# A change to a kernel

A Trainium2 kernel in Tile. Each change is traced through the code before it is run; then its result is given, and at the end why.

## The inputs

From the reference program:

~~~python
D_MODEL = 2048
BATCH = 1
SEQ = 128
DEPTH = 4
DEC_BATCH = 1
DEC_SEQ = 256
PAST_LEN = 128
GRID_W = 64
N_MIXERS = 3
HEAD_DIM = 128
EPS = 1e-6
NEG_INF = -1e30
ROPE_THETA = 10000.0
WIN_HEADS = D_MODEL // HEAD_DIM
WIN_KV_HEADS = WIN_HEADS // 4
WIN_WIDTH = WIN_HEADS * HEAD_DIM
WIN_KV_WIDTH = WIN_KV_HEADS * HEAD_DIM
WINDOW = 128
BLOCK = 128
NAT_HEADS = D_MODEL // HEAD_DIM
NAT_WIDTH = NAT_HEADS * HEAD_DIM
NAT_ROWS = 8
NAT_COLS = 16
NAT_QCOLS = 16
NAT_KCOLS = NAT_QCOLS + NAT_COLS
GMLP_WIDTH = 2 * D_MODEL
GMLP_GROUPS = 16
CHUNK = 128
kernel_name = 'hybrid_diffusion_prefix_step'
_drawn_inputs = setup_inputs
def setup_inputs(seed: int = 0) -> dict:
    key = jax.random.key(seed)
    ks = iter(jax.random.split(key, 32))
    nrm = lambda shape: jax.random.normal(next(ks), shape, jnp.float32)
    n_win, n_nat, n_gm = _n_of_kind(0), _n_of_kind(1), _n_of_kind(2)
    d = D_MODEL
    return {
        'x_prompt': nrm((BATCH, SEQ, d)),
        'x_sample': nrm((DEC_BATCH, DEC_SEQ, d)),
        'cache_win_k': nrm((DEC_BATCH, n_win, PAST_LEN, WIN_KV_HEADS, HEAD_DIM)),
        'cache_win_v': nrm((DEC_BATCH, n_win, PAST_LEN, WIN_KV_HEADS, HEAD_DIM)),
        'cache_nat_k': nrm((DEC_BATCH, n_nat, PAST_LEN, NAT_HEADS, HEAD_DIM)),
        'cache_nat_v': nrm((DEC_BATCH, n_nat, PAST_LEN, NAT_HEADS, HEAD_DIM)),
        'c': nrm((DEC_BATCH, d)),
        'c_ctx': nrm((d,)),
        'norm_g': 1.0 + 0.02 * nrm((DEPTH, d)),
        'w_ada': nrm((DEPTH, d, 3 * d)) * (0.2 * d ** -0.5),
        'b_ada': 0.02 * nrm((DEPTH, 3 * d)),
        'win_w_in': nrm((n_win, d, 2 * WIN_WIDTH + 2 * WIN_KV_WIDTH)) * d ** -0.5,
        'win_q_norm': 1.0 + 0.02 * nrm((n_win, HEAD_DIM)),
        'win_k_norm': 1.0 + 0.02 * nrm((n_win, HEAD_DIM)),
        'win_sink': nrm((n_win, WIN_HEADS)),
        'win_w_out': nrm((n_win, WIN_WIDTH, d)) * WIN_WIDTH ** -0.5,
        'nat_w_in': nrm((n_nat, d, 4 * NAT_WIDTH)) * d ** -0.5,
        'nat_q_norm': 1.0 + 0.02 * nrm((n_nat, HEAD_DIM)),
        'nat_k_norm': 1.0 + 0.02 * nrm((n_nat, HEAD_DIM)),
        'nat_rel_bias': 0.5 * nrm((n_nat, NAT_HEADS, 2 * NAT_ROWS - 1, 2 * NAT_COLS - 1)),
        'nat_w_out': nrm((n_nat, NAT_WIDTH, d)) * NAT_WIDTH ** -0.5,
        'gmlp_w_in': nrm((n_gm, d, 3 * GMLP_WIDTH)) * d ** -0.5,
        'gmlp_ln_g': 1.0 + 0.02 * nrm((n_gm, GMLP_WIDTH)),
        'gmlp_ln_b': 0.02 * nrm((n_gm, GMLP_WIDTH)),
        'gmlp_w_s': nrm((n_gm, GMLP_GROUPS, CHUNK, CHUNK)) * CHUNK ** -0.5,
        'gmlp_b_s': 1.0 + 0.02 * nrm((n_gm, GMLP_GROUPS, CHUNK)),
        'gmlp_w_out': nrm((n_gm, GMLP_WIDTH, d)) * GMLP_WIDTH ** -0.5,
    }
def setup_inputs(seed=0):
    import zlib
    import numpy as np
    out = dict(_drawn_inputs(seed))
    spreads = {}
    factors = {'cache_win_k': 8.0,
     'cache_win_v': 8.0,
     'cache_nat_k': 8.0,
     'cache_nat_v': 8.0,
     'norm_g': 2.816,
     'win_q_norm': 8.0,
     'win_k_norm': 2.699,
     'win_sink': 64.0,
     'win_w_out': 3.019,
     'nat_q_norm': 8.0,
     'nat_k_norm': 2.992,
     'nat_rel_bias': 8.0,
     'nat_w_out': 4.09,
     'gmlp_ln_g': 8.0,
     'gmlp_ln_b': 8.0,
     'gmlp_b_s': 8.0}
    for name, (base, spread) in spreads.items():
        noise = np.random.default_rng([zlib.crc32(name.encode()), seed]).standard_normal(out[name].shape)
        drawn = base * np.exp(spread * noise) if base else spread * noise
        out[name] = __import__('jax').numpy.asarray(drawn.astype(out[name].dtype))
    for name, factor in factors.items():
        out[name] = (out[name] * factor).astype(out[name].dtype)
    return out
~~~

## The kernel

This version passes the check below. Parts that the changes do not touch are left out, as marked.

~~~python
from itertools import chain
import concourse.bass as bass
import concourse.tile as tile
from concourse import mybir
from concourse.masks import make_identity
F32 = mybir.dt.float32
F32R = mybir.dt.float32r
BF16 = mybir.dt.bfloat16
AF = mybir.ActivationFunctionType
ALU = mybir.AluOpType
AX = mybir.AxisListType
P = 128
T = 384
D = 2048
EPS = 1e-6
NEG = -1e30
NR, NH, NL = 4, 3, 3
ADA_SLACK = 1.2
HEAD_GAP = (3, 4, 4, 3)
WO_AT = (5, 10)
MAIN_CP = (2, 3)
R_AT = (1, 3, 5, 6, 8, 9, 11, 12)
TAIL = 2
PE_ADA = {1: (4, 5, 6, 7), 2: (6, 7), 3: (6, 7)}
CUT = (4, 7, 10)
RD, PD = 5, 2
NPAIR, NXP = 9, 4
def _bcast(ap, axis, n):
    a = [list(x) for x in ap.ap]
    a.insert(axis, [0, n])
    return bass.AP(ap.tensor, ap.offset, a)
class _Eng:
    def __init__(self, rec, name):
        self._r, self._n = rec, name
    def __getattr__(self, op):
        def f(*a, **k):
            self._r.ops.append((self._n, op, a, k))
        return f
class Rec:
    def __init__(self, nc):
        self.real, self.ops = nc, []
        for e in ("tensor", "vector", "scalar", "gpsimd", "sync"):
            setattr(self, e, _Eng(self, e))
    def emit(self):
        for e, op, a, k in self.ops:
            getattr(getattr(self.real, e), op)(*a, **k)
class Net:
    def __init__(self, tc, pool, psum, dram, a):
        self.tc, self.nc, self.a = tc, Rec(tc.nc), a
        self.pe_t = self.dve_t = self.act_t = self.slot_t = 0.0
        self.lr = {}
        def t(name, cols, dt=F32):
            return pool.tile([P, cols], dt, name=name, tag=name)
        self.pool, self.seq = pool, 0
        self.hH, self.hL = t("hH", 16 * T, F32R), t("hL", 16 * T, F32R)
        self.pm, self.px = list(range(NPAIR)), []
        self.xt = [None] * NXP
        self.raw = [t(f"raw{i}", 1024) for i in range(NR)]
        self.H = [t(f"H{i}", 1024, F32R) for i in range(NH)]
        self.L = [t(f"L{i}", 1024, F32R) for i in range(NL)]
        self.araw = [None, None]
        self.cbc = t("cbc", 2048)
        self.qT = t("qT", 2 * T, F32R)
        self.aux = t("aux", 1536)
        self.junk = t("junk", 1024, BF16)
        self.ident = t("ident", P)
        self.identR = t("identR", P, F32R)
        self.ones = t("ones", P)
        self.mask = t("mask", 256, F32R)
        self.sel = t("sel", 4)
        self.spad = t("spad", 64)
        self.sT = t("sT", 32)
        self.normg = t("normg", 64)
        self.bada = t("bada", 192)
        self.sink = t("sink", 32)
        self.gk, self.gq = t("gk", P), t("gq", P)
        self.ada = [t(f"ada{i}", 96) for i in range(2)]
        self.accA = t("accA", 32)
        self.Av = [t(f"Av{i}", 32) for i in range(2)]
        self.st = [t(f"st{i}", 12) for i in range(6)]
        self.st_i = 0
        self.sm = [t(f"sm{i}", 24) for i in range(2)]
        self.cqs = [t(f"cq{i}", 12) for i in range(4)]
        self.c12 = t("c12", 12)
        self.bn = t("bn", 3 * 8 * 6)
        self.mv = t("mv", 6)
        self.bk = [psum.tile([P, 512], F32, name=f"bk{i}", tag=f"bk{i}") for i in range(8)]
        self.srow = dram.tile([2, D], F32, name="srow", tag="srow")
        self.xs = dram.tile([P, 16 * T], F32, name="xs", tag="xs")
        self.misc = []
        self.headq, self.heads, self.head_gap = [], [], 99
        self.heads_done = 0
        self.convq, self.conv_limit, self.conv_done, self.burst = [], 0, 0, 1
        self.ada_half, self.ada_wait, self.ada_hold = -1, 0, False
        self.units, self.uw, self.ua, self.ur, self.nd, self.pos = [], 0, 0, 0, 0, 0
        self.r_done = self.r_bank = None
    @staticmethod
    def _n(ap):
        n = 1
        for s in ap.shape[1:]:
            n *= s
        return n
    def dma(self, out, in_):
        self.nc.sync.dma_start(out, in_)
    def _v(self, cost):
        self.dve_t = max(self.dve_t, self.slot_t) + cost
    def mm(self, out, lhsT, rhs, start, stop, **kw):
        self.pe_t += max(self._n(rhs) * (4 if rhs.dtype == F32 else 1), 128) / 2400 + 0.003
        self.nc.tensor.matmul(out, lhsT, rhs, start=start, stop=stop, **kw)
    def mm3(self, out, aH, aL, bH, bL, start, stop):
        self.mm(out, aH, bH, start, False)
        self.mm(out, aH, bL, False, False)
        self.mm(out, aL, bH, False, stop)
    def trR(self, out, in_):
        self.pe_t += 0.057
        self.nc.tensor.transpose(out.bitcast(F32R), in_, self.identR)
    def vtt(self, out, in0, in1, op):
        self._v(self._n(out) / 960 + 0.07)
        self.nc.vector.tensor_tensor(out=out, in0=in0, in1=in1, op=op)
    def vts(self, out, in0, s1, s2, op0, op1=None):
        self._v(self._n(out) / 1920 + 0.13)
        if op1 is None:
            self.nc.vector.tensor_scalar(out=out, in0=in0, scalar1=s1, scalar2=None, op0=op0)
        else:
            self.nc.vector.tensor_scalar(out=out, in0=in0, scalar1=s1, scalar2=s2, op0=op0, op1=op1)
    def vstt(self, out, in0, s, in1, op0, op1):
        self._v(self._n(out) / 960 + 0.13)
        self.nc.vector.scalar_tensor_tensor(out=out, in0=in0, scalar=s, in1=in1, op0=op0, op1=op1)
    def vttr(self, out, in0, in1, op0, op1, scalar, acc):
        self._v(self._n(out) / 960 + 0.13)
        self.nc.vector.tensor_tensor_reduce(out=out, in0=in0, in1=in1, op0=op0, op1=op1, scale=1.0,
                                            scalar=scalar, accum_out=acc)
    def vcopy(self, out, in_):
        self._v(self._n(out) / 960 + 0.07)
        self.nc.vector.tensor_copy(out, in_)
    def vmax(self, out, in_):
        self._v(self._n(in_) / 960 + 0.07)
        self.nc.vector.tensor_reduce(out=out, in_=in_, op=ALU.max, axis=AX.X)
    def act(self, out, in_, f=AF.Copy, **kw):
        self.act_t = max(self.act_t, self.slot_t) + self._n(in_) / 1190 + (0.25 if kw else 0.1)
        self.nc.scalar.activation(out, in_, f, **kw)
    def ev(self, out, in_):
        if self.act_t <= self.dve_t:
            self.act(out, in_)
        else:
            self.vcopy(out, in_)
    def split(self, h, l, src):
        self.act(h, src)
        self.vtt(l, src, h.bitcast(F32), ALU.subtract)
    def pow(self, out, in_):
        n = self._n(out)
        self.nc.gpsimd.tensor_tensor(out=out, in0=in_, in1=self.c12[:, :n], op=ALU.pow)
    def new(self, tag, cols, dt=F32):
        self.seq += 1
        return self.pool.tile([P, cols], dt, name=f"{tag}_{self.seq}", tag=tag)
    def palloc(self, pref="m", dt=F32):
        for p in ((self.px, self.pm) if pref == "x" else (self.pm, self.px)):
            if p:
                i = p.pop(0)
                return i, self.new(f"pair{i}", 1536, dt)
        raise RuntimeError("no pair free")
    def prel(self, pr):
        i = pr[0]
        (self.pm if i < NPAIR else self.px).append(i)
    def scratch(self):
        a, b, c, d = (self.new(n, 896) for n in ("Pt", "PH", "PTH", "PLT"))
        self.S, self.rbc = d[:, :T], d[:, T:2 * T]
        self.sqs, self.diag = (b[:, :T], c[:, 512:896]), b[:, T:2 * T]
        self.htmp = [a[:, :T], a[:, T:2 * T], b[:, :T]]
        self.arow = c[:, :256]
    def xc(self, b):
        return self.xt[b // 4][:, b % 4 * T:(b % 4 + 1) * T]
    def stat(self):
        self.st_i = (self.st_i + 1) % len(self.st)
        return self.st[self.st_i]
    def gbank(self):
        self.g_i = (self.g_i + 1) % len(self.gl)
        if self.gl[self.g_i] == self.r_bank:
            self.g_i = (self.g_i + 1) % len(self.gl)
        return self.bk[self.gl[self.g_i]]
    def abank(self):
        self.a_i = (self.a_i + 1) % len(self.al)
        return self.bk[self.al[self.a_i]]
    def banks(self, g, a):
        self.gl, self.al, self.g_i, self.a_i = g, a, -1, -1
    def start_stream(self, units):
        self.units = units
        self.idx, cnt = [], {"w": 0, "a": 0}
        for k, _ in units:
            k = "a" if k == "a" else "w"
            self.idx.append(cnt[k])
            cnt[k] += 1
        self.at = {q: [i for i, (k, _) in enumerate(units) if k == q] for q in "war"}
        self.freed, self.a_used = [False] * cnt["w"], 0
        self.at_a, self.a_last = {}, {}
        self.prepped = 0
    def a_place(self, n):
        if n < 64:
            n = n % 12
            return (f"pair{n}", 1536) if n < 8 else (("araw0", "araw1", "ck", "cv")[n - 8], 1024)
        n %= 11
        return (f"pair{n}", 1536) if n < 9 else (("ck", "cv")[n - 9], 1024)
    def slot(self, i):
        return self.at_a[i][:, :1024] if self.units[i][0] == "a" else self.raw[self.idx[i] % NR]
    def dma_upto(self, n):
        while self.nd <= n and self.nd < len(self.units):
            k, m = self.units[self.nd][0], self.idx[self.nd]
            if k != "a" and m >= NR and not self.freed[m - NR]:
                break
            if k == "a":
                tag, cols = self.a_place(m)
                if self.a_last.get(tag, -1) >= self.a_used:
                    break
                self.a_last[tag] = m
                self.at_a[self.nd] = self.new(tag, cols)
            self.dma(self.slot(self.nd), self.units[self.nd][1])
            self.nd += 1
    def prep(self, upto):
        while self.prepped <= upto and self.prepped < len(self.at["w"]):
            j = self.at["w"][self.prepped]
            if self.nd <= j:
                self.dma_upto(j)
            if self.nd <= j:
                return
            w = self.prepped
            self.split(self.H[w % NH], self.L[w % NL], self.slot(j))
            self.lr[w] = self.dve_t
            self.freed[self.idx[j]] = True
            self.prepped += 1
    def ahead(self, w):
        ws = self.at["w"]
        self.dma_upto(ws[min(w + RD, len(ws) - 1)])
    def take(self, pd=PD):
        w = self.uw
        self.uw += 1
        self.pos = self.at["w"][w] + 1
        self.slot_t = self.pe_t
        self.ahead(w)
        self.prep(w + pd)
        assert self.prepped > w
        self.ahead(w)
        self.pe_t = max(self.pe_t, self.lr[w])
        return self.H[w % NH], self.L[w % NL]
    def take_raw(self, k):
        n = self.ua if k == "a" else self.ur
        i = self.at[k][n]
        self.ahead(self.prepped - 1)
        self.dma_upto(i)
        assert self.nd > i
        if k == "a":
            self.ua += 1
        else:
            self.ur += 1
        return i, self.slot(i)
    def raw_done(self, i):
        if self.units[i][0] == "a":
            self.a_used += 1
        else:
            self.freed[self.idx[i]] = True
    def bg(self):
        self.step_r()
        self.step_heads()
        if max(self.dve_t, self.act_t) < self.pe_t + 2:
            self.step_misc()
        self.step_conv()
        self.step_ada()
    def step_misc(self):
        for g in list(self.misc):
            try:
                next(g)
            except StopIteration:
                self.misc.remove(g)
    def spawn(self, g):
        try:
            next(g)
        except StopIteration:
            return
        self.misc.append(g)
    def step_heads(self):
        self.head_gap += 1
        for g in list(self.heads):
            try:
                next(g)
            except StopIteration:
                self.heads.remove(g)
                self.heads_done += 1
        if self.headq and self.head_gap >= HEAD_GAP[self.ada_layer] and self.headq[0][0]():
            g = self.headq.pop(0)[1]()
            next(g)
            self.heads.append(g)
            self.head_gap = 0
    def step_conv(self, burst=0):
        n, burst = 0, burst or self.burst
        while self.convq and n < burst and self.conv_done < self.conv_limit:
            ready, src = self.convq[0]
            if not ready():
                return
            self.convq.pop(0)
            c = self.conv_done % 16
            self.split(self.hH[:, c * T:(c + 1) * T], self.hL[:, c * T:(c + 1) * T], src())
            self.conv_done += 1
            n += 1
    def force(self, what, cond):
        n = 0
        while not cond():
            n += 1
            assert n < 400, what
            self.step_heads()
            self.step_misc()
            if what == "conv":
                self.step_conv(8)
    @staticmethod
    def dve_chunks(l):
        return 16 - 2 * len(PE_ADA[l]) - (2 * len(MAIN_CP) if l == 1 else 0)
    def ada_plan(self):
        self.aseq = []
        segs = [(0, 2)] + [(l, p) for l in (1, 2, 3) for p in range(3)]
        for s, (l, p) in enumerate(segs):
            if p == 2:
                nbs = [32 + c for c in range(16)]
            else:
                nbs = [part * 16 + c for c in range(8 * p, 8 * p + 8) for part in range(2) if c < self.dve_chunks(l)]
            for n, half in enumerate((0, 1) if s % 2 == 0 else (1, 0)):
                self.aseq += [(l, p, nb, i, half, n) for i, nb in enumerate(nbs)]
        self.ada_at = self.ada_dma = 0
    def ada_fetch(self):
        while self.ada_dma < min(self.ada_at + 2, len(self.aseq)):
            l, _, nb, _, half, _ = self.aseq[self.ada_dma]
            self.araw[self.ada_dma % 2] = self.new(f"araw{self.ada_dma % 2}", 1024)
            self.dma(self.araw[self.ada_dma % 2], self.a["w_adaT"][l, nb, half])
            self.ada_dma += 1
    def ada_one(self):
        l, p, nb, i, half, second = self.aseq[self.ada_at]
        if half != self.ada_half:
            self.ada_half = half
            for cond in range(2):
                self.dma(self.cbc[:, cond * 1024:(cond + 1) * 1024],
                         self.srow[cond:cond + 1, half * 1024:(half + 1) * 1024].to_broadcast([P, 1024]))
            self.ada_wait = 1
            return
        r = self.araw[self.ada_at % 2]
        for cond in range(2):
# ... lines 343 to 345 left out
            else:
                init, out = self.bada[:, l * 48 + nb:l * 48 + nb + 1], acc
            self.vttr(self.junk, r, self.cbc[:, cond * 1024:(cond + 1) * 1024], ALU.mult, ALU.add, init, out)
        self.ada_at += 1
    def step_ada(self):
        if self.ada_at >= len(self.aseq) or self.ada_hold:
            return
        self.ada_fetch()
        if self.ada_wait > 0:
            self.ada_wait -= 1
            return
        l, p = self.aseq[self.ada_at][:2]
        if l > self.ada_layer + 1 or (self.ada_layer == 0 and (l, p) == (1, 2)):
            return
        if self.dve_t + 2.4 <= self.pe_t + ADA_SLACK:
            self.ada_one()
    def ada_need(self, l, p):
        while self.ada_at < len(self.aseq) and self.aseq[self.ada_at][:2] <= (l, p):
            self.ada_fetch()
            self.ada_one()
    def mod(self, l, p, cond, c):
        col = cond * 48 + p * 16 + c
        return self.ada[l % 2][:, col:col + 1]
    def make_A(self, l, c0=0, n=16):
        ada = self.ada[l % 2].rearrange("p (c m) -> p c m", c=2)
        av = self.Av[l % 2].rearrange("p (c m) -> p c m", c=2)
        g = _bcast(self.normg[:, l * 16 + c0:l * 16 + c0 + n], 1, 2)
        self.vstt(av[:, :, c0:c0 + n], ada[:, :, 16 + c0:16 + c0 + n], 1.0, g, ALU.add, ALU.mult)
    def setup(self):
        nc, a = self.nc, self.a
        self.scratch()
        craw, th = self.arow[:, :32], self.arow[:, 32:64]
        self.dma(craw, a["cT"])
        for i in range(NXP):
            self.xt[i] = self.new(f"pair{NPAIR + i}", 1536)
            self.dma(self.xt[i], a["xT"][:, i * 1536:(i + 1) * 1536])
        self.dma_upto(10)
        nc.scalar.dma_start(self.sel, a["sel"])
        self.act(th, craw, AF.Tanh, scale=0.5)
        make_identity(nc.real, self.ident)
        nc.vector.memset(self.ones, 1.0)
        nc.vector.memset(self.c12, -0.5)
        self.vstt(th, th, 1.0, craw, ALU.add, ALU.mult)
        self.vts(self.sT, th, 0.5, None, ALU.mult)
        self.pad_s()
        nc.scalar.dma_start(self.normg, a["normg"])
        nc.scalar.dma_start(self.bada, a["bada"])
    def pad_s(self):
        self.nc.vector.memset(self.spad, 0.0)
        self.vcopy(self.spad.rearrange("p (k m) -> p k m", m=32)[:, :, 0:2],
                   self.sT[:, :4].rearrange("p (k m) -> p k m", m=2))
    def setup2(self, step):
        crow, rtmp = self.cbc, self.aux
        if step == 0:
            self.dma(crow[0:2, :], self.a["crow"])
            self.dma(self.sink, bass.AP(self.a["sink"].tensor, 0, [[0, P], [1, 32]]))
            self.act(self.identR, self.ident)
        elif step < 3:
            r = crow[0:2, (step - 1) * 1024:step * 1024]
            self.act(rtmp[0:2, :1024], r, AF.Tanh, scale=0.5)
            self.vstt(rtmp[0:2, :1024], rtmp[0:2, :1024], 1.0, r, ALU.add, ALU.mult)
            self.vts(r, rtmp[0:2, :1024], 0.5, None, ALU.mult)
        elif step == 3:
            self.dma(self.srow, crow[0:2, :])
    def ssq(self, b, last):
        if b == 0:
            self.act(self.S, self.xc(b), AF.Square)
        else:
            self.sq = self.sqs[b % 2]
            self.act(self.sq, self.xc(b), AF.Square)
            if not last:
                self.vtt(self.S, self.S, self.sq, ALU.add)
    def rstd1(self, bank):
        st, st2 = self.stat(), self.stat()
        for n, src in enumerate((self.S, self.sq)):
            for t in range(3):
                self.mm(bank[:, t:t + 1], src[:, t * P:(t + 1) * P], self.ones[:, 0:1], n + t == 0, n + t == 3,
                        skip_group_check=True)
        self.vts(st[:, :3], bank[:, :3], 1.0 / D, EPS, ALU.mult, ALU.add)
        self.pow(st2[:, :3], st[:, :3])
        self.rst = st2
    def rstd2(self, bank):
        for t in range(3):
            d = self.diag[:, t * P:(t + 1) * P]
            self.vts(d, self.ident, self.rst[:, t:t + 1], None, ALU.mult)
            self.mm(bank[:, t * P:(t + 1) * P], self.ones, d, t == 0, t == 2, skip_group_check=True)
        self.act(self.rbc, bank[:, :T])
        self.rbank = bank
    def h_step(self, l, c, p):
        if c is not None:
            tmp = self.htmp[c % 3]
            self.vtt(tmp, self.xc(c), self.rbc if c > 1 else self.rbank[:, :T], ALU.mult)
            av = self.Av[l % 2]
            parts = [(lo, hi, av[:, k * 16 + c:k * 16 + c + 1], self.mod(l, 0, k, c)) for k, lo, hi in ((0, 0, P), (1, P, T))]
            if c % 2 == 0:
                for lo, hi, s, b in parts:
                    self.vts(tmp[:, lo:hi], tmp[:, lo:hi], s, b, ALU.mult, ALU.add)
        if p is not None:
            h = self.hH[:, p * T:(p + 1) * T]
            self.act(h, self.htmp[p % 3])
        if c is not None and c % 2:
            for lo, hi, s, b in parts:
                self.act(tmp[:, lo:hi], tmp[:, lo:hi], AF.Identity, scale=s, bias=b)
        if p is not None:
            self.vtt(self.hL[:, p * T:(p + 1) * T], self.htmp[p % 3], h.bitcast(F32), ALU.subtract)
    def h_ahead(self, l, load=None):
        self.ada_hold = True
        def step(c):
            if c == 8 and self.dve_chunks(l) > 8:
                self.ada_need(l, 1)
                self.make_A(l, 8, self.dve_chunks(l) - 8)
            if c <= 16:
                self.h_step(l, c if c < 16 else None, c - 1 if c else None)
        for c in range(3):
            step(c)
        def pre(j):
            if j in (1, 3):
                self.outs(j // 2)
            if j == 3 and load:
                load()
            step(2 * j + 3)
            step(2 * j + 4)
            if j == 6:
                self.ada_hold = False
            if j == 7:
                self.px = list(range(NPAIR, NPAIR + NXP))
        return pre
    def a_unit(self, bank, H, L, c0, start, stop):
        for j in range(8):
            c = c0 + j
            hh, hl = self.hH[:, c * T:(c + 1) * T], self.hL[:, c * T:(c + 1) * T]
            w = slice(j * P, (j + 1) * P)
            self.mm(bank[:, :T], H[:, w], hh, start and j == 0, False)
            self.mm(bank[:, :T], H[:, w], hl, False, False)
            self.mm(bank[:, :T], L[:, w], hh, False, stop and j == 7)
    def b_unit(self, bk3, H, L, k):
        for j in range(2):
            c = 2 * k + j
            w = slice(j * 512, (j + 1) * 512)
            for t in range(3):
                o = c * T + t * P
                self.mm3(bk3[t], self.hH[:, o:o + P], self.hL[:, o:o + P], H[:, w], L[:, w], c == 0, c == 15)
    def a_blocks(self, n, last=False):
        banks = [self.gbank() for _ in range(n)]
        for p in range(2):
            for i in range(n):
                H, L = self.take()
                self.a_unit(banks[i], H, L, p * 8, p == 0, p == 1)
                if p == 0:
                    if last and i == n - 1:
                        self.conv_limit, self.burst = 8, 4
                    self.bg()
                else:
                    yield banks[i]
    def b_block(self, pre=None):
        bk3 = [self.gbank() for _ in range(3)]
        for k in range(8):
            H, L = self.take()
            if pre:
                pre(k)
            self.b_unit(bk3, H, L, k)
            if k < 7:
                self.bg()
        return bk3
    def x_load(self, l, b):
        i = NPAIR + b // 4
        if b % 4 == 0:
            self.force("xpair", lambda: i in self.px)
            self.px.remove(i)
            self.xt[b // 4] = self.new(f"pair{i}", 1536)
        src = self.a["xT"] if l == 0 else self.xs
        self.dma(self.xc(b), src[:, b * T:(b + 1) * T])
    def w_out(self, l, parts, pairs):
        last = l == 3
        lag = []
        def store(b):
            self.dma((self.a["y"] if last else self.xs)[:, b * T:(b + 1) * T], self.xc(b))
        def flush():
            for b in lag:
                if b < 15 or last:
                    store(b)
                if not last:
                    self.ssq(b, b == 15)
            lag.clear()
        banks = self.bk[4:6]
        def units(n0, n1):
            for n in range(n0, n1):
                c, u = divmod(n, 8)
                self.pe_ada_unit(banks[c], u, *self.take_raw("a"))
                if n == 7:
                    self.act(self.arow, banks[0][:, :256])
        for b in range(3):
            self.x_load(l, b)
        for p in range(parts):
            self.force("conv", lambda: self.conv_done >= 8 * p + 8)
            self.burst = 1
            if p == parts - 1:
                for i in pairs:
                    self.prel(i)
                assert len(self.pm) == NPAIR, self.pm
                self.scratch()
            for b in range(16):
                H, L = self.take()
                if p == 0 and b < 13:
                    self.x_load(l, b + 3)
                flush()
                bank = self.gbank()
                self.a_unit(bank, H, L, (p % 2) * 8, True, True)
                for cond, lo, hi in ((0, 0, P), (1, P, T)):
                    xs = self.xc(b)[:, lo:hi]
                    self.vstt(xs, bank[:, lo:hi], self.mod(l, 2, cond, b), xs, ALU.mult, ALU.add)
                if p == parts - 1:
                    lag.append(b)
                if p == parts - 1 and b >= 12:
                    self.ada_hold = True
                if b < 15 or p < parts - 1:
                    self.bg()
                if p == parts - 1 and not last:
                    if b == 14:
                        units(0, CUT[0])
                    for n, cp in enumerate(PE_ADA[l + 1][:-2]):
                        if b == WO_AT[n]:
                            self.pe_ada_mm(self.bk[5])
                        elif b == WO_AT[n] + 1:
                            self.pe_ada_out(l + 1, cp, self.bk[5])
            self.conv_limit = max(self.conv_limit, 8 * p + 24)
        flush()
        if not last:
# ... lines 574 to 579 left out
            def outs(c):
                self.pe_ada_out(l + 1, PE_ADA[l + 1][c - 2], banks[c])
                if c == 0:
                    self.act(self.arow, banks[1][:, :256])
            self.outs = outs
    def squares(self, pr, st, lo, hi):
        for i in range(lo, hi):
            self.act(self.junk[:, :P], pr[:, i * P:(i + 1) * P], AF.Square, accum_out=st[:, i:i + 1])
    def rope(self, X, C, S):
        ti = self.palloc("x")
        tmp = ti[1][:, :512]
        xv = X.rearrange("p (h a b f) -> p h a b f", h=4, a=2, b=2)
        tv = tmp.rearrange("p (h a b f) -> p h a b f", h=4, a=2, b=2)
        sv = S.rearrange("p (a b f) -> p a b f", a=2, b=2)
        for b in range(2):
            self.vtt(tv[:, :, :, b, :], xv[:, :, :, 1 - b, :], _bcast(sv[:, :, b, :], 1, 4), ALU.mult)
        x3 = X.rearrange("p (h d) -> p h d", h=4)
        self.vtt(x3, x3, _bcast(C, 1, 4), ALU.mult)
        self.vtt(X, X, tmp, ALU.add)
        self.prel(ti)
    def evac3(self, bk3, pr):
        for t in range(3):
            self.act(pr[:, t * 512:(t + 1) * 512], bk3[t])
    def k_gen(self, kind, li, grp, pi):
# ... lines 604 to 613 left out
        for t in range(3):
# ... lines 615 to 618 left out
            else:
                X = pr[:, t * 512:(t + 1) * 512]
# ... lines 621 to 631 left out
        hi, lo = self.palloc("x", F32R), self.palloc("x", F32R)
# ... lines 633 to 667 left out
        lo, hi, ri = self.palloc("m", F32R), self.palloc("m", F32R), self.palloc("x")
# ... lines 669 to 673 left out
        def gen():
            self.split(H[:, :512], L[:, :512], raw)
            grp["v"] = (hi, lo)
            yield
            dst = self.a["new_nat_v"] if kind == "nat" else self.a["new_win_v"][li]
            n = grp["n"] * 512 if kind == "nat" else 0
            self.dma(dst[:, n:n + 512], raw)
            self.prel(ri)
# ... lines 682 to 702 left out
        hi, lo = self.palloc("x", F32R), self.palloc("x" if grp["n"] < 3 else "m", F32R)
# ... lines 704 to 760 left out
        for t, lo, hi, src in seg:
# ... lines 762 to 774 left out
        for t, lo, hi, _ in seg:
# ... lines 776 to 792 left out
        bank = self.abank()
# ... lines 794 to 807 left out
    def bias_load(self, h):
        rb = self.a["relb"]
        bt = self.aux[:, (h % 2) * 768:(h % 2) * 768 + 768].rearrange("p (t k) -> p t k", t=2)
        for t in range(2):
            for r in range(2):
                rq = 2 * t + r
                self.dma(bt[64 * r:64 * r + 64, t, :256], rb[h, :, (7 - rq) * 64:(11 - rq) * 64])
    def z_blocks(self, h, n=1, last=False):
        for bank in self.a_blocks(n, last):
            if h % 4 == 0:
                self.zp.append(self.palloc())
            z = self.zz(h)
            self.act(z, bank[:, :T], AF.Tanh, scale=0.5)
            self.vstt(z, z, 1.0, bank[:, :T], ALU.add, ALU.mult)
            h += 1
            self.zdone = h
            self.bg()
    def zz(self, h):
        return self.zp[h // 4][1][:, (h % 4) * T:(h % 4 + 1) * T]
# ... lines 827 to 862 left out
    def tables(self, kind):
        t = self.tb[1]
        self.act(self.mask, t[:, 512:768])
        if kind == "win":
            for i in range(4):
                v = self.aux[:, i * 256:(i + 1) * 256].rearrange("p (t d) -> p t d", t=2)
                self.vtt(v, v, _bcast(t[:, i * P:(i + 1) * P], 1, 2), ALU.mult)
        self.prel(self.tb)
    def attn_layer(self, l, kind, li):
# ... lines 872 to 874 left out
        def kb(bk3, grp):
            pi = self.palloc("x")
            self.evac3(bk3, pi[1])
            self.spawn(self.k_gen(kind, li, grp, pi))
        def qb(bk3, grp):
            self.px.sort()
            pi = self.palloc("x")
            self.evac3(bk3, pi[1])
            self.spawn(self.q_gen(kind, li, grp, pi))
        def queue(grp, kvg):
            for i in range(4):
                h = grp["n"] * 4 + i
                def ready(h=h):
                    ok = "q" in grp and "k" in kvg and "v" in kvg and self.zdone >= h + (l == 3)
                    if ok and "cache" not in kvg:
                        if "asked" not in kvg and self.heads_done == h:
                            kvg["asked"] = True
                            self.spawn(self.cache_gen(kind, li if kind == "win" else h // 4, kvg))
                        return False
                    return ok
                self.headq.append((ready, lambda h=h: self.head(kind, li, h, grp, kvg, self.zz)))
        def load():
            self.tables_load(kind, li)
        grps = [{"n": g, "cq": self.cqs[g]} for g in range(4)]
# ... lines 899 to 955 left out
        def loads(nb):
            self.dma(lng, bass.AP(a["lng"].tensor, nb * 512, [[0, P], [1, 512]]))
            self.dma(lnb, bass.AP(a["lnb"].tensor, nb * 512, [[0, P], [1, 512]]))
        def loads2(nb):
            self.dma(wsb, a["wsT"][:, nb * 256:(nb + 1) * 256])
            self.dma(bsb, bass.AP(a["bs"].tensor, nb * 256, [[0, P], [1, 256]]))
# ... lines 962 to 978 left out
        def norm_gen(nb):
            pr = vp[nb][1]
            for t in range(3):
                v = pr[:, t * 512:(t + 1) * 512]
                self.vts(v, v, self.mv[:, 2 * t:2 * t + 1], st2[:, t:t + 1], ALU.subtract, ALU.mult)
                self.vtt(v, v, lng, ALU.mult)
                self.vtt(v, v, lnb, ALU.add)
                yield
            if nb < 7:
                loads(nb + 1)
# ... lines 989 to 1033 left out
    def pe_ada_unit(self, bank, u, i, r):
        pad = self.spad.rearrange("p (k m) -> p k m", k=2)
        for j in range(2):
            kc = 2 * u + j
            w = self.sT[:, 2 * kc:2 * kc + 2] if u else pad[:, j, :]
            for part in range(2):
                g = 2 * j + part
                self.pe_t -= 0.32
                self.mm(bank[32 * g:32 * g + (2 if u else 32), :256], w, r[:, j * 512 + part * 256:j * 512 + part * 256 + 256],
                        u == 0, u == 7, tile_position=(0, 32 * g))
        self.raw_done(i)
    def pe_ada_mm(self, bank, between=None):
        for u in range(8):
            self.pe_ada_unit(bank, u, *self.take_raw("a"))
            if between:
                between(u)
        self.act(self.arow, bank[:, :256])
    def pe_ada_out(self, l, cp, small):
        for k in range(2):
            self.mm(small[:, 256 + k * 4:260 + k * 4], self.arow[:, k * P:(k + 1) * P], self.sel, True, True)
        out = self.ada[l % 2].rearrange("p (c a k) -> p c a k", c=2, a=3)[:, :, 0:2, 2 * cp:2 * cp + 2]
        bb = self.bada[:, l * 48:l * 48 + 48].rearrange("p (a k) -> p a k", a=3)[:, 0:2, 2 * cp:2 * cp + 2]
        for cond in range(2):
            self.vtt(out[:, cond], small[:, 256:264].rearrange("p (k a c) -> p c a k", c=2, a=2)[:, cond], bb, ALU.add)
        self.make_A(l, 2 * cp, 2)
# ... lines 1059 to 1077 left out
    def startup(self):
        kb, vb, sb = self.bk[0:3], self.bk[3:6], self.bk[6:8]
# ... lines 1080 to 1083 left out
        def groups(cp):
            for bk3 in (kb, vb):
                H, L = self.take(0)
                for j in range(2):
                    c = 2 * cp + j
                    w = slice(j * 512, (j + 1) * 512)
                    for t in range(3):
                        o = c * T + t * P
                        self.mm3(bk3[t], self.hH[:, o:o + P], self.hL[:, o:o + P], H[:, w], L[:, w], c == 0, c == 15)
                        yield
        def gate(cp, banks):
            H, L = self.take(0)
# ... lines 1096 to 1108 left out
        def steps(it, n=16):
            for _ in range(n):
                next(it, None)
# ... lines 1112 to 1157 left out
    def gate_gen(self):
        for h in range(4):
            z, pi = self.zz(h), self.palloc("x")
            th = pi[1][:, :T]
            self.act(th, z, AF.Tanh, scale=0.5)
            self.vstt(z, th, 1.0, z, ALU.add, ALU.mult)
            self.prel(pi)
            self.zdone = h + 1
            yield
    def plan(self):
        a, u = self.a, []
        self.r_cps, late, ends = list(MAIN_CP), [], []
# ... lines 1170 to 1185 left out
        for l in range(4):
            if l in (0, 3):
                li = l // 3
                B = lambda nb: [a["win_B"][li, nb, k] for k in range(8)]
# ... lines 1190 to 1211 left out
            elif l == 1:
                B = lambda nb: [a["nat_B"][nb, k] for k in range(8)]
# ... lines 1214 to 1226 left out
        for end, t in reversed(list(zip(ends, late))):
# ... lines 1228 to 1245 left out
def _tileA(w):
    k, n = w.shape
    return w.reshape(k // 1024, 8, P, n // P, P).transpose(0, 3, 2, 1, 4).reshape(k // 1024, n // P, P, 1024)
def _tileB(w):
    k, n = w.shape
    return w.reshape(k // 256, 2, P, n // 512, 512).transpose(3, 0, 2, 1, 4).reshape(n // 512, k // 256, P, 1024)
def _arrays(inp):
# ... lines 1253 to 1284 left out
    C = np.stack([cos, cos], axis=2).reshape(2, P, P)
    S = np.stack([-sin, sin], axis=2).reshape(2, P, P)
# ... lines 1287 to 1317 left out
_OUTS = {"y": (P, 16 * T), "new_win_k": (2, P, 512), "new_win_v": (2, P, 512),
         "new_nat_k": (P, 2048), "new_nat_v": (P, 2048)}
def build(shapes):
    import concourse.bacc as bacc
    nc = bacc.Bacc("TRN2", target_bir_lowering=False, num_devices=1, dynamic_dma_scratch_size=1024)
    a = {}
    for n, s in shapes.items():
        a[n] = nc.dram_tensor("i_" + n, s, F32, kind="ExternalInput").ap()
    for n, s in _OUTS.items():
        a[n] = nc.dram_tensor("o_" + n, s, F32, kind="ExternalOutput").ap()
    with tile.TileContext(nc) as tc:
        with tc.tile_pool(name="sb", bufs=1) as pool, \
                tc.tile_pool(name="ps", bufs=1, space=bass.MemoryType.PSUM) as psum, \
                tc.tile_pool(name="dr", bufs=1, space=bass.MemoryType.DRAM) as dram, \
                tc.manual_schedule():
            net = Net(tc, pool, psum, dram, a)
            net.run()
            net.nc.emit()
    return nc, net
def kernel(**inputs):
    from concourse.bass_utils import run_bass_kernel_spmd
    arrays = _arrays(inputs)
    nc, _ = build({n: v.shape for n, v in arrays.items()})
    r = run_bass_kernel_spmd(nc, [{"i_" + n: v for n, v in arrays.items()}], core_ids=[0]).results[0]
    y = r["o_y"].reshape(P, 16, T).transpose(1, 0, 2).reshape(D, T).T
    return (y[None, :P].copy(), y[None, P:].copy(),
            r["o_new_win_k"].transpose(0, 1, 2).reshape(1, 2, P, 4, P),
            r["o_new_win_v"].reshape(1, 2, P, 4, P),
            r["o_new_nat_k"].reshape(1, 1, P, 16, P),
            r["o_new_nat_v"].reshape(1, 1, P, 16, P))
~~~

## The check

Each version is built for the chip and then run in the instruction-level simulator with its race detector on. The run must end, and the outputs must be finite and agree with the reference within bounds. A version can fail by a data race, a semaphore race, a deadlock, NaN or inf, wrong values, a read of memory that it has not written, or a refusal by the build. The simulator fills memory that was never written with NaN and refuses most reads of bytes that still belong to an earlier tile. Tile gives a tile its slot at its first write; tiles of one tag take their slots in the order in which the code first writes them, while other ready work may be reordered; a deadlock over slots is found when the kernel is built.

## Change 1, to the kernel above

~~~diff
--- before.py
+++ after.py
@@ -1,3 +1,5 @@
+import heapq
+import re
 from itertools import chain
 import concourse.bass as bass
 import concourse.tile as tile
@@ -33,16 +35,231 @@
     def __init__(self, rec, name):
         self._r, self._n = rec, name
     def __getattr__(self, op):
-        def f(*a, **k):
-            self._r.ops.append((self._n, op, a, k))
-        return f
+        return lambda *a, **k: self._r.add(self._n, op, a, k)
 class Rec:
+    GRAIN = 8
+    OUTS = ("out", "accum_out")
     def __init__(self, nc):
-        self.real, self.ops = nc, []
+        self.real, self.ops, self.bytes = nc, [], {}
         for e in ("tensor", "vector", "scalar", "gpsimd", "sync"):
             setattr(self, e, _Eng(self, e))
+        self.wr, self.rd, self.bank, self.tiles, self.main = {}, {}, {}, {}, None
+    @staticmethod
+    def span(ap):
+        if not hasattr(ap, "tensor"):
+            ap = ap[:, :]
+        name = re.match(r"[A-Za-z]+\d*", ap.tensor.name).group()
+        p = [[int(v) for v in x] for x in ap.ap]
+        if name in ("i", "o"):
+            return None
+        if name in ("xs", "srow"):
+            return name, 0, 8, name
+        lo = int(ap.offset) % max(p[0][0], 1)
+        hi = lo + sum(s * (n - 1) for s, n in p[1:] if s > 0) + 1
+        return name, lo, hi, ap.tensor.name
+    @staticmethod
+    def cols(ap):
+        n = 1
+        for s in ap.shape[1:]:
+            n *= s
+        return n
+    def cost(self, e, op, a, k):
+        n = self.cols(a[0] if a else k["out"])
+        if e == "tensor":
+            if op == "transpose":
+                d = 84 if a[0].dtype == F32R else 109
+            elif "tile_position" in k:
+                d = 128
+            elif a[2].dtype == F32R:
+                d = max((n + 32) / 2.4, 112)
+            else:
+                d = max(4 * (n + 16) / 2.4, 224)
+            return d, d + 190
+        if e == "vector":
+            if op == "tensor_tensor_reduce":
+                return n / 0.96 + 250, n / 0.96 + 330
+            if op in ("tensor_tensor", "tensor_copy", "bn_stats", "tensor_reduce"):
+                m = self.cols(k.get("in_", a[1] if len(a) > 1 else None)) if op == "tensor_reduce" else 512 if op == "bn_stats" else n
+                d = m / 0.96 + 72
+            elif op == "scalar_tensor_tensor":
+                d = n / 0.96 + (129 if hasattr(k["scalar"], "ap") else 70)
+            elif op == "tensor_scalar":
+                d = n / 1.92 + 190
+            else:
+                d = n / 0.96 + 90
+            return d, d + 90
+        if e == "scalar":
+            if op == "dma_start":
+                return 400, 2600
+            d = n / 1.2 + 97 + (75 if hasattr(k.get("scale"), "ap") or hasattr(k.get("bias"), "ap") else 0)
+            d += 95 if "accum_out" in k else 0
+            return d, d + 115
+        if e == "gpsimd":
+            return 650 + 140 * n, 750 + 140 * n
+        return 330, 2100
+    def dma_bytes(self, a):
+        n = 1
+        for s in a[0].shape:
+            n *= s
+        return n * 4
+    def add(self, e, op, a, k):
+        i = len(self.ops)
+        w = [k[x] for x in self.OUTS if x in k] + ([a[0]] if a else [])
+        r = [v for x, v in k.items() if x not in self.OUTS] + list(a[1:])
+        w = [self.span(x) for x in w]
+        r = [self.span(x) for x in r if hasattr(x, "ap") or hasattr(x, "tensor")]
+        data, order = set(), set()
+        G = self.GRAIN
+        for s in r + w:
+            if s:
+                t = self.tiles.get(s[0])
+                if t is None or t[0] != s[3]:
+                    for x in t[1] if t else ():
+                        (order if self.ops[x][0] == e else data).add(x)
+                    self.tiles[s[0]] = s[3], [i]
+                elif t[1][-1] != i:
+                    order.add(t[1][0])
+                    t[1].append(i)
+        for s in r:
+            if s:
+                for g in range(s[1] // G, (s[2] - 1) // G + 1):
+                    x = self.wr.get((s[0], g))
+                    if x is not None:
+                        data.add(x)
+        for s in w:
+            if s:
+                for g in range(s[1] // G, (s[2] - 1) // G + 1):
+                    x = self.wr.get((s[0], g))
+                    if x is not None:
+                        (order if self.ops[x][0] == e == "tensor" else data).add(x)
+                    for x in self.rd.get((s[0], g), ()):
+                        (order if self.ops[x][0] == e else data).add(x)
+                if s[0][:2] == "bk" and e == "tensor":
+                    x = self.bank.get(s[0])
+                    if x is not None:
+                        order.add(x)
+                    self.bank[s[0]] = i
+        if e == "tensor" and any(s and s[0] in ("hH", "hL") for s in r):
+            if self.main is not None:
+                order.add(self.main)
+            self.main = i
+        self.ops.append((e, op, a, k))
+        for s in r:
+            if s:
+                for g in range(s[1] // G, (s[2] - 1) // G + 1):
+                    self.rd.setdefault((s[0], g), []).append(i)
+        for s in w:
+            if s:
+                for g in range(s[1] // G, (s[2] - 1) // G + 1):
+                    self.wr[s[0], g] = i
+                    self.rd[s[0], g] = []
+        if not hasattr(self, "dep"):
+            self.dep, self.dur, self.lat, self.eng, self.load = [], [], [], [], []
+        order -= data
+        self.dep.append([(x, True) for x in data] + [(x, False) for x in order])
+        d, l = self.cost(e, op, a, k)
+        self.dur.append(d)
+        self.lat.append(l)
+        self.eng.append("tensor vector scalar gpsimd sync".split().index(e))
+        self.load.append(self.dma_bytes(a) / 395.0 if op == "dma_start" else 0)
+    SEM = 45
+    def ready_at(self, i, start, done, margin=0):
+        t, e = 0.0, self.eng[i]
+        for x, data in self.dep[i]:
+            v = start[x] + 1
+            if data:
+                v = done[x] + (35 if self.eng[x] == e else self.SEM if e else self.SEM + margin)
+            if v > t:
+                t = v
+        return t
+    def in_order(self):
+        n = len(self.ops)
+        free, dma = [0.0] * 5, 0.0
+        start, done = [0.0] * n, [0.0] * n
+        for i in range(n):
+            e = self.eng[i]
+            t = max(free[e], self.ready_at(i, start, done))
+            start[i] = t
+            free[e] = t + self.dur[i]
+            if self.load[i]:
+                dma = max(dma, t + 700) + self.load[i]
+                done[i] = max(dma + 1300, t + self.lat[i])
+            else:
+                done[i] = t + self.lat[i]
+        return start, done
+    def due(self, start):
+        n = len(self.ops)
+        late = [1e12] * n
+        for i in range(n - 1, -1, -1):
+            if self.eng[i] == 0:
+                late[i] = start[i]
+            for x, data in self.dep[i]:
+                v = late[i] - (self.lat[x] + self.load[x] + self.SEM if data else 0)
+                if v < late[x]:
+                    late[x] = v
+        return late
+    MARGIN = 250
+    def schedule(self, late):
+        n = len(self.ops)
+        succ, left = [[] for _ in range(n)], [0] * n
+        for i in range(n):
+            left[i] = len(self.dep[i])
+            for x, _ in self.dep[i]:
+                succ[x].append(i)
+        start, done = [0.0] * n, [0.0] * n
+        free, dma = [0.0] * 5, 0.0
+        wait, ready = [[] for _ in range(5)], [[] for _ in range(5)]
+        key = [float(i) if self.eng[i] == 0 else late[i] for i in range(n)]
+        for i in range(n):
+            if not left[i]:
+                heapq.heappush(wait[self.eng[i]], (0.0, i))
+        count = 0
+        while count < n:
+            best, be = None, None
+            for e in range(5):
+                if ready[e]:
+                    t = free[e]
+                elif wait[e]:
+                    t = max(free[e], wait[e][0][0])
+                else:
+                    continue
+                if best is None or t < best:
+                    best, be = t, e
+            e, t = be, best
+            while wait[e] and wait[e][0][0] <= t:
+                i = heapq.heappop(wait[e])[1]
+                heapq.heappush(ready[e], (key[i], i))
+            i = ready[e][0][1]
+            if e in (1, 2) and wait[e]:
+                end, hold = t + self.dur[i], None
+                for est, j in wait[e]:
+                    if est < end and late[j] < end and late[j] < late[i] and (hold is None or est < hold):
+                        hold = est
+                if hold is not None:
+                    free[e] = hold
+                    continue
+            heapq.heappop(ready[e])
+            start[i] = t
+            free[e] = t + self.dur[i]
+            if self.load[i]:
+                dma = max(dma, t + 700) + self.load[i]
+                done[i] = max(dma + 1300, t + self.lat[i])
+            else:
+                done[i] = t + self.lat[i]
+            count += 1
+            for s in succ[i]:
+                left[s] -= 1
+                if not left[s]:
+                    heapq.heappush(wait[self.eng[s]], (self.ready_at(s, start, done, self.MARGIN), s))
+        return start, done
+    def order(self, passes=3):
+        start, done = self.in_order()
+        for _ in range(passes):
+            start, done = self.schedule(self.due(start))
+        return sorted(range(len(self.ops)), key=lambda i: (start[i], i))
     def emit(self):
-        for e, op, a, k in self.ops:
+        for i in self.order():
+            e, op, a, k = self.ops[i]
             getattr(getattr(self.real, e), op)(*a, **k)
 class Net:
     def __init__(self, tc, pool, psum, dram, a):
~~~

### Trace

1. Hunks in order.
- Imports `heapq` and `re`; no buffers.
- `_Eng.__getattr__` now calls `Rec.add` instead of appending to `ops`.
- `Rec` gains `span`, `cost`, `add` (dependency sets `data` and `order`, keyed by base name and 8-element grain, plus tile succession `tiles`, PSUM `bank` chain, `main` chain over hH/hL matmuls), and `in_order`, `due`, `schedule`, `order`.
- `emit` issues the recorded ops in `self.order()`. No tile, tag, shape or bank is added. Every op in SBUF, bk0..bk7, `xs` and `srow` may move. Tile derives dependencies from the emitted order, so any edge that `add` misses becomes a different program.

2. Is the emitted order a topological order of `dep`? `ready_at` gives `start[x] + 1` for order edges and `done[x] + ...` for data edges, so a successor starts strictly after its predecessor. An op enters `wait` only when `left[s]` reaches 0. The hold branch sets `free[e] = hold`; every `wait[e]` entry left has `est > t`, so time advances and the loop ends. `sorted(... key=(start[i], i))` therefore respects every recorded edge.

3. Base names. The regex `[A-Za-z]+\d*` maps `pair3_57` to `pair3`, `araw0_12` to `araw0`, `Pt_4` to `Pt`, `ck_9` to `ck`. `i_xT` gives `i` and `o_y` gives `o`; both return None. Inputs are read-only. Output stores: `y` block b is stored once when `last` (flush, `b < 15 or last`); `new_nat_v` is written at `grp["n"] * 512`, distinct for n = 0..3. `ident` and `identR`, `H0` and `hH`, `st0` and `sT` stay distinct keys. `xs` and `srow` collapse into one grain, `0, 8`, which keeps every write of them in recorded order against their other writes and reads.

4. Offsets and grains. `lo = offset % p[0][0]` drops the partition. For `bt[64 * r:...]` on `aux` (row 1536), r = 1, h odd, t = 1: the offset is 64·1536 + 768 + 384, so lo = 1152 and hi = 1408. The two partition halves fall on the same grains, which only adds edges. Broadcast dims from `_bcast` have step 0 and are skipped by `s > 0`, which is correct for the extent. Strided views such as the `pe_ada_out` output cover first to last element, a superset.

5. Does one `wr` entry per grain lose a writer? In `squares`, i = 0..7 write `st[:, i]`, all in grain 0. Each write takes an edge to the previous `wr`, so writer 7 follows 6 back to 0. A reader of column 2 depends on the latest writer, which transitively follows writer 2. On a write `rd` is cleared, but the writer has just taken edges to those readers, and later writers chain behind it. The final emitted order needs only the chain.

6. Are grains counted in a consistent unit? The printed bitcasts are F32 to F32R and back, both 4 bytes; `junk` is always BF16. Any narrower view would be in the left-out bodies.

7. Are all operands captured? Writes are `out`, `accum_out` and `a[0]`. Reads are other keywords and `a[1:]` having `.ap` or `.tensor`. `vttr`'s `scalar=init`, `act`'s `scale=s, bias=b` and `vts`'s `scalar1` are slices, hence captured. Whole tiles appear as operands: `self.identR` in `trR`, `self.ones` in `rstd2`, `self.sel` in `pe_ada_out`, `self.junk`. `cost` reads `a[2].dtype` and `a[0].shape` on such tiles, as the passing `mm` and `_n` already do. If such a tile had neither `.ap` nor `.tensor`, the read would be dropped from `r`. The `span` fallback `ap[:, :]` serves an object with `.ap` but no `.tensor`. Which attributes a tile carries is not printed, so this stays an open risk and not a finding.

8. Tile succession on one tag (`bufs=1`). On the first access under a new name, the op takes edges to every access in `t[1]` of the previous tile. Later accesses take `order.add(t[1][0])`, so they follow that first access. Trip through `a_place`: n = 0 uses `pair0`, n = 12 uses `pair0` again. The DMA for 12 is recorded only once `a_last.get(tag) < a_used`, after the matmuls of `pe_ada_unit` on unit 0 have been recorded. It therefore gets edges to them. `araw0` in `ada_fetch`: the fetch for `ada_at + 1` targets the other tag, and the fetch for `ada_at + 2` is recorded after `ada_at += 1`. First writes of one tag keep their order, so neither a slot cycle nor a read of a stale tile follows from these lines.

9. One weakness in the same block: `elif t[1][-1] != i`, after a new entry `[i]`, skips repeated operands of the same op, which is harmless. Recorded accesses that alternate between old and new tiles of a tag would merely reset the entry with full edges.

10. PSUM accumulation. `start=True` clears written bits over the whole bank on the quadrants written, as the Trainium skill's page "PSUM — Partial Sum Buffer" states. Could reordering put a `start` inside another group? `self.bank[s[0]]` chains all tensor writes to one `bkN` in recorded order. In `rstd1` on one bank: n + t = 0 carries start, and the five other matmuls follow it in order. `pe_ada_unit`: u = 0 starts quadrants 0..3, u = 1..7 accumulate, and the order is fixed by the chain. `pe_ada_out` writes columns 256:264 of the bank passed as `small` with start after the group, also chained. Each bank sees the same matmul sequence as before.

11. A VectorE or ScalarE read of some columns can now move relative to a matmul into other columns of the bank, for example `act(self.arow, bank[:, :256])` against the writes at 256:264. Those matmuls read `arow`, a data edge. Elsewhere the start flag clears bits and leaves data, so values are unchanged. Tile serialises two engines on one bank tile from the emitted order.

12. `make_identity(nc.real, self.ident)` bypasses the recorder and was already issued before `emit`; it still precedes all readers of `ident`.

13. `cost` on printed ops: `memset` has `a[0]`; `vmax` passes `in_`; `tensor_reduce` evaluates `a[1] if len(a) > 1 else None` safely. Hidden engine state: `accum_out` ops are self-contained in the printed calls. The bodies of head, k_gen, q_gen, gmlp_layer (bn_stats) and startup are left out and are not guessed at.

14. Semaphores stay Tile's; no wait or increment is written by hand, and none is removed.

15. Weighing. No certain fault appears in the printed lines. Possible ones, in order: a whole-tile read dropped from `r` (step 7), giving an unwritten read, then an operand passed unusually in left-out code. The riskiest new access is a DMA into a reused `pair` tag hoisted early, closed by `for x in t[1] if t else ():` in `add`. The forecast is a pass.

Verdict before the run: it passes the check (chance of passing: 70 in 100).

### Result

The version passed the check.

## Why change 1 passed

A near version deadlocked:

~~~text
DeadlockException: Deadlock detected!
Tile pair11_79_205 (needed by I-2075, InstActivation from kernel.py::250) is waiting for a slot of tag 'pair11' of pool 'sb' (bufs=1); all of that tag's slots are held by pair11_99_225.
If the tiles on a line above must be live at the same time, raise bufs= for their tag or give some of them another tag.
  line 1544, in kernel: nc, _ = build({n: v.shape for n, v in arrays.items()})
  line 1532, in build: with tile.TileContext(nc) as tc:
~~~

From that version to this one (the hunks that bear on the fault; 3 others are left out):

~~~diff
--- before.py
+++ after.py
@@ -44,5 +44,5 @@
         for e in ("tensor", "vector", "scalar", "gpsimd", "sync"):
             setattr(self, e, _Eng(self, e))
-        self.wr, self.rd, self.bank = {}, {}, {}
+        self.wr, self.rd, self.bank, self.tiles, self.main = {}, {}, {}, {}, None
     @staticmethod
     def span(ap):
@@ -54,8 +54,8 @@
             return None
         if name in ("xs", "srow"):
-            return name, 0, 8
+            return name, 0, 8, name
         lo = int(ap.offset) % max(p[0][0], 1)
         hi = lo + sum(s * (n - 1) for s, n in p[1:] if s > 0) + 1
-        return name, lo, hi
+        return name, lo, hi, ap.tensor.name
     @staticmethod
     def cols(ap):
@@ -111,4 +111,14 @@
         data, order = set(), set()
         G = self.GRAIN
+        for s in r + w:
+            if s:
+                t = self.tiles.get(s[0])
+                if t is None or t[0] != s[3]:
+                    for x in t[1] if t else ():
+                        (order if self.ops[x][0] == e else data).add(x)
+                    self.tiles[s[0]] = s[3], [i]
+                elif t[1][-1] != i:
+                    order.add(t[1][0])
+                    t[1].append(i)
         for s in r:
             if s:
~~~

The change may reorder any recorded op, and the pool has `bufs=1`, so the tiles that `new` makes under one `pair{i}` tag (for `palloc`, `x_load` and others) take turns in one slot. Tile gives the slot at the first write (the rule of the check), so a later tile written first holds it.

For SBUF tiles the printed part of the near version's change gave edges only by base name and 8-element grain. Two tiles of one tag that touch different columns got no edge. Its message fits this: `pair11_79_205` waits for the slot held by `pair11_99_225`. `new` raises `seq` on each call and puts it in the name, so 79 is the older tile, overtaken by 99. The message does not name the columns involved.

This version returns `ap.tensor.name` from `span` and keeps `self.tiles`. On a new name, `for x in t[1] if t else ():` puts the first access after every access of the previous tile, and `order.add(t[1][0])` keeps the tile's later accesses behind that first one. Each tile of a tag is therefore finished before the next starts, whatever columns it uses. The starting kernel was protected by emitting in recorded order. A version with only this block added was not run.

On a chip. No chip run of this version is shown, and a pass in the simulator leaves that open.

The trace in hindsight. Step 8 decided it: the `tiles` block keeps tiles of one tag in succession, the line the deadlocked version lacked. The result settles step 7's doubt, which rested on unprinted tile attributes: if any whole-tile read was dropped from `r`, it produced no fault in this run. It also settles, for this run, steps 6 and 13, which rested on left-out bodies. Step 15 illustrated the risk with a hoisted DMA into a `pair` tag; the near version's message shows the same mechanism on `pair11`, but the activation it names is the op that waits for the older tile, and it does not say which op wrote the newer tile first.

To carry over. When a change reorders recorded ops before Tile sees them and tags with `bufs=1` are reused, check that every access of a new tile follows all accesses of the tag's previous tile. Edges from overlapping columns alone miss tiles that use different parts of the slot.
